# A change to a kernel

A Trainium2 kernel in raw Bass for eight cores. Each change is traced through the code before it is run; then its result is given, and at the end why.

## The inputs

From the reference program:

~~~python
D_MODEL = 1024
BATCH = 8
SEQ = 4096
DEPTH = 1
HEAD_DIM = 64
A_HEADS = D_MODEL // (2 * HEAD_DIM)
A_KV_HEADS = max(1, A_HEADS // 4)
A_WINDOW = 128
B_HEADS = D_MODEL // (2 * HEAD_DIM)
B_PATTERNS = ((128, 1), (512, 4), (2048, 16))
BLOCK = 128
ROPE_THETA = 10000.0
EPS = 1e-6
NEG = -1e30
A_WIDTH = A_HEADS * HEAD_DIM
A_KV_WIDTH = A_KV_HEADS * HEAD_DIM
B_WIDTH = B_HEADS * HEAD_DIM
MIX_WIDTH = A_WIDTH + B_WIDTH
IN_SPLITS = (A_WIDTH, A_KV_WIDTH, A_KV_WIDTH, A_WIDTH, B_WIDTH, B_WIDTH, B_WIDTH, B_WIDTH)
IN_WIDTH = sum(IN_SPLITS)
def setup_inputs(seed: int = 0) -> dict:
    key = jax.random.key(seed)
    ks = jax.random.split(key, 10)
    f32 = jnp.float32
    x = jax.random.normal(ks[0], (BATCH, SEQ, D_MODEL), f32)
    norm_gain = 1.0 + 0.1 * jax.random.normal(ks[1], (DEPTH, D_MODEL), f32)
    w_in = jax.random.normal(ks[2], (DEPTH, D_MODEL, IN_WIDTH), f32) * D_MODEL ** -0.5
    q_norm_a = 1.0 + 0.1 * jax.random.normal(ks[3], (DEPTH, HEAD_DIM), f32)
    k_norm_a = 1.0 + 0.1 * jax.random.normal(ks[4], (DEPTH, HEAD_DIM), f32)
    sinks_a = 0.5 * jax.random.normal(ks[5], (DEPTH, A_HEADS), f32)
    q_norm_b = 1.0 + 0.1 * jax.random.normal(ks[6], (DEPTH, HEAD_DIM), f32)
    k_norm_b = 1.0 + 0.1 * jax.random.normal(ks[7], (DEPTH, HEAD_DIM), f32)
    w_out = jax.random.normal(ks[8], (DEPTH, MIX_WIDTH, D_MODEL), f32) * MIX_WIDTH ** -0.5
    return {"x": x, "norm_gain": norm_gain, "w_in": w_in,
            "q_norm_a": q_norm_a, "k_norm_a": k_norm_a, "sinks_a": sinks_a,
            "q_norm_b": q_norm_b, "k_norm_b": k_norm_b, "w_out": w_out}
~~~

## The kernel

This version passes the check below. Parts that the changes do not touch are left out, as marked.

~~~python
import math
import numpy as np
import ml_dtypes
import concourse.bass as bass
import concourse.mybir as mybir
from collections import namedtuple
from contextlib import ExitStack
from concourse.bass_utils import run_bass_kernel_spmd
F32 = mybir.dt.float32
BF16 = mybir.dt.bfloat16
AF = mybir.ActivationFunctionType
ALU = mybir.AluOpType
S = 4096
D = 1024
E_IN = 3328
NCORES = 8
EPS = 1e-6
TB = 512
NTB = S // TB
NR, NA, NJJ = 4, 4, 32
C_QA, C_KA, C_VA, C_GA, C_QB, C_KB, C_VB, C_GB = 0, 512, 640, 768, 1280, 1792, 2304, 2816
QA, QB, KB = ([(_c + 128 * _i, _g, _k, _t + _i) for _i in range(4)]
              for _c, _g, _k, _t in ((C_QA, 0, "q", 0), (C_QB, 2, "q", 4), (C_KB, 3, "k", 1)))
QK = [(C_KA, 1, "k", 0), QA[0], QA[1], KB[0], QA[2], QA[3], KB[1], QB[0], QB[1], KB[2], QB[2], KB[3], QB[3]]
NQK = len(QK)
GATE = [C_GA + 128 * i for i in range(4)] + [C_GB + 128 * i for i in range(4)]
WCOLS = [512, 0, 1792, 256, 1280, 2048, 1536, 2304, 2560, 768, 1024, 2816, 3072]
def wblock(col):
    return next(i for i, a in enumerate(WCOLS) if a <= col < a + 256)
V_AFTER = {2: 0, 5: 1, 8: 2, 12: 3}
GROUPS = []
for _n in range(NTB):
    for _i in range(NQK):
        GROUPS.append((_n, "qk", _i))
        if _n and _i in V_AFTER:
            GROUPS.append((_n, "vb", V_AFTER[_i]))
    if _n == 0:
# ... lines 38 to 40 left out
NG = len(GROUPS) // NTB
def build_nc():
    nc = bass.Bass("TRN2", target_bir_lowering=False)
    dt = lambda name, shape, dtype, kind: nc.dram_tensor(name, shape, dtype, kind=kind).ap()
    x = dt("x", [S, D], F32, "ExternalInput")
    w_in = dt("w_in", [D, E_IN], F32, "ExternalInput")
    w_out = dt("w_out", [D, D], F32, "ExternalInput")
    gain_b = dt("gain_b", [128, D], F32, "ExternalInput")
    gvec = dt("gvec", [128, 4], F32, "ExternalInput")
    sinks_rep = dt("sinks_rep", [128, 4], F32, "ExternalInput")
    cosT = dt("cosT", [128, S], F32, "ExternalInput")
    sinT = dt("sinT", [128, S], F32, "ExternalInput")
    masks = dt("masks", [NMASK, 128, 2, 512], BF16, "ExternalInput")
    bones = dt("bones", [128, 128], BF16, "ExternalInput")
    rmat = dt("rmat", [128, 128], BF16, "ExternalInput")
    ident = dt("ident", [128, 128], BF16, "ExternalInput")
    out = dt("out", [S, D], F32, "ExternalOutput")
    QTs = dt("QTs", [8, 128, S], BF16, "Internal")
    KTs = dt("KTs", [5, 128, S], BF16, "Internal")
    GTs = dt("GTs", [8, 128, S], BF16, "Internal")
    VAs = dt("VAs", [S, 128], BF16, "Internal")
    VBs = dt("VBs", [S, 4, 128], BF16, "Internal")
    MTs = dt("MTs", [8, 128, S // 2], BF16, "Internal")
    with ExitStack() as ctx:
        sem = lambda n: ctx.enter_context(nc.semaphore(n))
        sems = lambda n, k: [sem(f"{n}{i}") for i in range(k)]
        sb = lambda n, s, d: ctx.enter_context(nc.sbuf_tensor(n, s, d))
        early = dict(Qc0=sb("Qc0", [128, S // NWIN], BF16), Kc0=sb("Kc0", [128, S], BF16),
                     Gc0=sb("Gc0", [128, S // NWIN], BF16), V1_0=sb("V1_0", [128, 17, 128], BF16),
                     mask_a=sb("mask_a", [128, 2, 512], BF16), ones_sb=sb("ones_sb", [128, 64], BF16),
                     sinkb=sb("sinkb", [128, 4], F32))
        with ExitStack() as c1:
            PB = projection_buffers(nc, c1)
        AB = attention_buffers(nc, ctx, early)
        OB = output_buffers(nc, ctx)
        OB.update(st_ps=AB["st_ps"], ol_ps=AB["ol_ps"], wo16=AB["wo16"], acc=AB["acc"], mixw=AB["mixw"])
        d_wo = sem("d_wo")
        P = project(nc, sem, sems, dict(x=x, w_in=w_in, gain_b=gain_b, gvec=gvec, cosT=cosT, sinT=sinT, bones=bones,
                                        rmat=rmat, ident=ident, QTs=QTs, KTs=KTs, GTs=GTs, VAs=VAs, VBs=VBs), PB)
        A = attend(nc, sem, sems, dict(masks=masks, sinks_rep=sinks_rep, w_out=w_out, QTs=QTs, KTs=KTs, GTs=GTs,
                                       VAs=VAs, VBs=VBs, MTs=MTs), AB, P, d_wo)
        O = output(nc, sem, sems, dict(x=x, MTs=MTs, out=out), OB, A, d_wo)
        def tensor(e):
            P["tensor"](e)
            A["tensor"](e)
            O["tensor"](e)
        def scalar(e):
            P["scalar"](e)
            A["scalar"](e)
            O["scalar"](e)
        def vector(e):
            P["vector"](e)
            A["vector"](e)
            O["vector"](e)
        def gpsimd(e):
            P["gpsimd"](e)
            A["gpsimd"](e)
        def sync(e):
            P["sync"](e, lambda: A["sync"](e, True))
            A["sync"](e, False)
            O["sync"](e)
# ... lines 102 to 108 left out
NXT, NCH, NSO, NSG, NPJ, NKP = 4, 5, 6, 4, 4, 2
def projection_buffers(nc, c1):
    sb = lambda n, s, d: c1.enter_context(nc.sbuf_tensor(n, s, d))
    with ExitStack() as c0:
        tr_ps = [c0.enter_context(nc.psum_tensor(f"tr_ps{i}", [128, 8, 128], BF16)) for i in range(4)]
    ps = lambda n, s: c1.enter_context(nc.psum_tensor(n, s, F32))
    return dict(
        w16=sb("w16", [128, 8, E_IN], BF16), gainb=sb("gainb", [128, D], F32), gv=sb("gv", [128, 4], F32),
        bones_sb=sb("bones_sb", [128, 128], BF16), rmat_sb=sb("rmat_sb", [128, 128], BF16),
# ... lines 118 to 132 left out
        ms_ps=[ps(f"ms_ps{i}", [128, TB]) for i in range(2)], rot_ps=[ps(f"rot_ps{i}", [128, TB]) for i in range(2)])
def project(nc, sem, sems, T, B):
    w16, gainb, gv, bones_sb, rmat_sb, ident_sb = (B[n] for n in ("w16", "gainb", "gv", "bones_sb", "rmat_sb", "ident_sb"))
    xt, xs16, junk16, ss, rstd, xsT = (B[n] for n in ("xt", "xs16", "junk16", "ss", "rstd", "xsT"))
# ... lines 137 to 150 left out
    def chain(n, i):
        return n * NQK + i
# ... lines 153 to 155 left out
    def wait_o16_free(e, k):
        if k >= NSO:
            if is_q(k - NSO):
                e.wait_ge(d_o16[k % NSO], 16 * qs_of_slot(k - NSO))
            else:
                e.wait_ge(s_kp, ks_upto(k - NSO))
# ... lines 162 to 164 left out
        n, kind, i = GROUPS[g - NPJ]
# ... lines 166 to 173 left out
    def pj(g):
        return pj_ps[g % NPJ]
    def wait_xsT(e, n):
        if n == 0:
            e.wait_ge(s_x0, 4)
        else:
            e.wait_ge(d_xsT[n % 2], 64 * ((n + 1) // 2))
    def load_x_tile(e, k):
        xv = T["x"].rearrange("(n j a r) d -> n r a j d", j=NJJ, a=NA, r=NR)
        for a in range(NA):
            e.dma_start(out=xt[k % NXT][32 * a:32 * a + 32, :], in_=xv[k // 4][k % 4][a]).then_inc(d_xt[k % NXT], 16)
    def stored(e, n):
        for s in range(NSO):
            e.wait_ge(d_o16[s], 16 * sum(is_q(k) for k in range(s, n * NQK, NSO)))
        for s in range(NKP):
            e.wait_ge(d_kp[s], 16 * len(range(s, ks_upto(n * NQK - 1), NKP)))
        for s in range(NSG):
            e.wait_ge(d_g16[s], 16 * len(range(s, n * 8, NSG)))
        for s in range(2):
            e.wait_ge(d_vst[s], 16 * 2 * n)
        e.wait_ge(d_vast, 16 * n)
    def tensor(e):
        def project_fm(n, g, col):
            wait_pj_free(e, g)
            wait_xsT(e, n)
            if n == 0:
                e.wait_ge(d_w[wblock(col)], 16)
            for dc in range(8):
                i = e.matmul(pj(g)[:], lhsT=w16[:, dc, col:col + 128], rhs=xsT[n % 2][:, dc, :],
                             start=(dc == 0), stop=(dc == 7))
            i.then_inc(s_pj, 1)
        def norm_and_rotate(k):
            e.wait_ge(s_sq, k + 1)
            if k >= 2:
                e.wait_ge(s_lnv, k - 1)
            e.matmul(ms_ps[k % 2][:], lhsT=bones_sb[:], rhs=sq16[k % NCH][:], start=True, stop=True).then_inc(s_ms, 1)
            e.wait_ge(s_qc, k + 1)
            if k >= 2:
                e.wait_ge(s_tb, k - 1)
            e.matmul(rot_ps[k % 2][:], lhsT=rmat_sb[:], rhs=qc16[k % NCH][:], start=True, stop=True).then_inc(s_rot, 1)
        def project_vb(n, g, j):
            wait_pj_free(e, g)
            if n == 0:
                e.wait_ge(d_w[wblock(C_VB)], 16)
                e.wait_ge(d_w[wblock(C_VB + 256)], 16)
            for dc in range(8):
                i = e.matmul(pj(g)[:], lhsT=xsT[n % 2][:, dc, j * 128:(j + 1) * 128], rhs=w16[:, dc, C_VB:C_VB + 512],
                             start=(dc == 0), stop=(dc == 7))
            i.then_inc(s_pj, 1)
        def project_va(n, g):
            wait_pj_free(e, g)
            for j in range(4):
                for dc in range(8):
                    i = e.matmul(pj(g)[:, 128 * j:128 * j + 128], lhsT=xsT[n % 2][:, dc, j * 128:(j + 1) * 128],
                                 rhs=w16[:, dc, C_VA:C_VA + 128], start=(dc == 0), stop=(dc == 7))
            i.then_inc(s_pj, 1)
        e.wait_ge(d_ident, 16)
        for j in range(4):
            e.wait_ge(s_xs16, j + 1)
            for c in range(8):
                i = e.transpose(out=tr_ps[j][:, c, :], in_=xs16[j][:, c * 128:(c + 1) * 128], identity=ident_sb[:])
            i.then_inc(s_tr, 1)
        for g, (n, kind, i) in enumerate(GROUPS):
            if kind == "qk":
                project_fm(n, g, QK[i][0])
            elif kind == "vb":
                project_vb(n, g, i)
            elif kind == "va":
                project_va(n, g)
            else:
                project_fm(n, g, GATE[i])
            if g and GROUPS[g - 1][1] == "qk":
                norm_and_rotate(chain(n, GROUPS[g - 1][2]))
    def scalar(e):
        def squares(k):
            e.wait_ge(d_xt[k % NXT], 64 * (k // NXT + 1))
            if k >= 1:
                e.wait_ge(s_ss, k)
            e.activation(out=junk16[:], in_=xt[k % NXT][:], func=AF.Square, accum_out=ss[:, k:k + 1]).then_inc(s_ss, 1)
        def rms(k0, k1):
            e.wait_ge(s_ss, k1)
            e.activation(out=rstd[:, k0:k1], in_=ss[:, k0:k1], func=AF.Ln, scale=1.0 / D, bias=EPS).then_inc(s_ln, k1 - k0)
            e.wait_ge(s_ln, k1)
            e.activation(out=rstd[:, k0:k1], in_=rstd[:, k0:k1], func=AF.Exp, scale=-0.5).then_inc(s_rs, k1 - k0)
# ... lines 258 to 281 left out
        def gate(n, g, gi):
            s = gi % NSG
            e.wait_ge(s_pj, g + 1)
            if n * 8 + gi >= NSG:
                e.wait_ge(d_g16[s], 16 * ((n * 8 + gi) // NSG))
            e.activation(out=g16[s][:], in_=pj(g)[:], func=AF.Silu).then_inc(s_g16, 1)
        def store_gate(n, gi):
            s = gi % NSG
            e.wait_ge(s_g16, n * 8 + gi + 1)
            e.dma_start(out=T["GTs"][gi][:, n * TB:(n + 1) * TB], in_=g16[s][:]).then_inc(d_g16[s], 16)
        def keep_turned(j):
            e.wait_ge(s_tr, j + 1)
            e.activation(out=xsT[0][:, :, j * 128:(j + 1) * 128], in_=tr_ps[j][:], func=AF.Copy).then_inc(s_x0, 1)
# ... lines 295 to 303 left out
        for g, (n, kind, i) in enumerate(GROUPS):
# ... lines 305 to 364 left out
        def copy_va(n, g):
            e.wait_ge(s_pj, g + 1)
            if n >= 1:
                e.wait_ge(d_vast, 16 * n)
            e.tensor_copy(out=vast[:], in_=pj(g)[:].rearrange("p (j e) -> p j e", j=4)).then_inc(s_va, 1)
        def keep_turned(j):
            e.wait_ge(s_tr, j + 1)
            e.tensor_copy(out=xsT[0][:, :, j * 128:(j + 1) * 128], in_=tr_ps[j][:]).then_inc(s_x0, 1)
# ... lines 373 to 378 left out
        for g, (n, kind, i) in enumerate(GROUPS):
# ... lines 380 to 397 left out
    def gpsimd(e):
        w_view = T["w_in"].rearrange("(c p) e -> p c e", p=128)
        def add(k):
            cs = k % NCH
            e.wait_ge(s_ta, k + 1)
            e.wait_ge(s_tb, k + 1)
            if k >= NCH:
                e.wait_ge(s_o16, k - NCH + 1)
            e.tensor_tensor(out=tc[cs][:], in0=ta[cs][:], in1=tb[cs][:], op=ALU.add).then_inc(s_tc, 1)
        def to_token_order(k):
            x = ks_upto(k) - 1
            e.wait_ge(s_o16, k + 1)
            if x >= NKP:
                e.wait_ge(d_kp[x % NKP], 16 * (x // NKP))
            e.tensor_copy(out=kp16[x % NKP][:].rearrange("p (j a r) -> p r a j", a=NA, r=NR),
                          in_=o16[k % NSO][:].rearrange("p (r a j) -> p r a j", a=NA, r=NR)).then_inc(s_kp, 1)
        for b, c in enumerate(WCOLS):
            if b == 1:
                e.wait_ge(d_xt[1], 64)
            e.dma_start(out=w16[:, :, c:c + 256], in_=w_view[:, :, c:c + 256]).then_inc(d_w[b], 16)
        for k in range(NTB * NQK):
            add(k)
            i = k % NQK
            for x in range(k - 4, k + 1) if i == NQK - 1 else (k - 4,):
                if i >= 4 and not is_q(x):
                    to_token_order(x)
    def sync(e, load_first_pair):
        vbv = T["VBs"].rearrange("(n j a r) m e -> n r a j m e", j=NJJ, a=NA, r=NR)
        vav = T["VAs"].rearrange("(n j a r) e -> n a j r e", j=NJJ, a=NA, r=NR)
        def load_x(k):
            if k >= NXT:
                e.wait_ge(s_xs16, k - NXT + 1)
            load_x_tile(e, k)
        def load_tables(n):
            if n >= 2:
                e.wait_ge(s_tb, (n - 1) * NQK)
            e.dma_start(out=cosb[n % 2][:], in_=T["cosT"][:, n * TB:(n + 1) * TB]).then_inc(d_cs[n % 2], 16)
            e.dma_start(out=sinb[n % 2][:], in_=T["sinT"][:, n * TB:(n + 1) * TB]).then_inc(d_cs[n % 2], 16)
        def store_qk(n, i):
            k = chain(n, i)
            cols = slice(n * TB, (n + 1) * TB)
            if is_q(k):
                e.wait_ge(s_o16, k + 1)
                e.dma_start(out=T["QTs"][QK[i][3]][:, cols], in_=o16[k % NSO][:]).then_inc(d_o16[k % NSO], 16)
            else:
                x = ks_upto(k) - 1
                e.wait_ge(s_kp, x + 1)
                e.dma_start(out=T["KTs"][QK[i][3]][:, cols], in_=kp16[x % NKP][:]).then_inc(d_kp[x % NKP], 16)
        def store_vb(n, j):
            k = n * 4 + j
            e.wait_ge(s_vb, k + 1)
            e.dma_start(out=vbv[n][j], in_=vst[k % 2][:]).then_inc(d_vst[k % 2], 16)
        def store_va(n):
            e.wait_ge(s_va, n + 1)
            e.dma_start(out=vav[n], in_=vast[:]).then_inc(d_vast, 16)
# ... lines 453 to 463 left out
        for n, kind, i in GROUPS:
            if kind == "qk":
# ... lines 466 to 472 left out
                if 0 < n < NTB - 1 and i in (3, 5, 7, 9):
                    turn_x(4 * (n + 1) + (i - 3) // 2)
                    if n + 2 < NTB:
                        load_x(4 * (n + 2) + (i - 3) // 2)
            elif kind == "vb":
                store_vb(n, i)
                if n == 0:
                    turn_x(4 + i)
                    load_x(8 + i)
            elif kind == "va":
                store_va(n)
            elif kind == "gate":
                if i == 0:
                    for x in range(NQK - 5, NQK):
                        store_qk(n, x)
                    if n == NTB - 2:
                        load_first_pair()
    return dict(tensor=tensor, scalar=scalar, vector=vector, gpsimd=gpsimd, sync=sync, stored=stored,
                s_pj=s_pj, s_g16=s_g16, s_lnv=s_lnv, s_tb=s_tb, s_va=s_va)
M_A1, M_B1, M_B4, M_B4F, M_B16, M_B16F = range(6)
NMASK = 6
LAG, NP = 3, 6
NWIN, NU = 2, 16
Job = namedtuple("Job", "u w c dil n r half mask col0 group first last")
Group = namedtuple("Group", "u w c kind n r last fin")
def make_jobs():
    jobs, groups = [], []
    for u in range(NU):
        w, c = u // 8, u % 8
        plans = []
        if c >= 4:
            for r in range(NR):
                plans.append(("res", 0, r, [(16, 0, r, h, M_B16, 0) for h in range(2)] if w else [(16, 0, r, 0, M_B16F, 0)]))
        for n in range(4 * w, 4 * w + 4):
            m1 = M_A1 if c < 4 else M_B1
            work = [(1, n, 0, h, m1, 128 if n == 0 and h == 0 else 0) for h in range(2)]
            if c >= 4:
                work += [(4, n, 0, h, M_B4, 0) for h in range(2)] if n else [(4, n, 0, 0, M_B4F, 0)]
            plans.append(("tok", n, 0, work))
        for kind, n, r, work in plans:
            for i, (dil, jn, jr, half, mask, col0) in enumerate(work):
                jobs.append(Job(u, w, c, dil, jn, jr, half, mask, col0, len(groups), i == 0, i == len(work) - 1))
            fin = sum(g.kind == "tok" for g in groups)
            groups.append(Group(u, w, c, kind, n, r, len(jobs) - 1, fin))
    return jobs, groups
JOBS, GROUPS_OUT = make_jobs()
NJ = len(JOBS)
ENDS = {g.last: i for i, g in enumerate(GROUPS_OUT)}
NFIN = sum(g.kind == "tok" for g in GROUPS_OUT)
UEND = [1 + max(k for k, j in enumerate(JOBS) if j.u == u) for u in range(NU)]
FEND = [4 * (u + 1) for u in range(NU)]
def attention_buffers(nc, ctx, E):
    sb = lambda n, s, d: ctx.enter_context(nc.sbuf_tensor(n, s, d))
    W = S // NWIN
    B = dict(E)
    B["Pb"] = [sb(f"Pb{i}", [128, 2, 512], BF16) for i in range(NP)]
    B["tot"] = [sb(f"tot{i}", [128, 2, TB], F32) for i in range(2)]
    B["Rt"] = [sb(f"Rt{i}", [128, TB], F32) for i in range(2)]
# ... lines 531 to 537 left out
    B["V16"] = [sb(f"V16_{i}", [128, 16, 2, 128], BF16) for i in range(2)]
    B["mask_b"] = sb("mask_b", [128, NMASK - 1, 2, 512], BF16)
    B["acc"] = sb("acc", [128, 2, W], F32)
    B["mixw"] = sb("mixw", [128, 8, W], BF16)
    B["wo16"] = sb("wo16", [128, 8, D], BF16)
    ps = lambda n: ctx.enter_context(nc.psum_tensor(n, [128, 2, 512], F32))
    B["st_ps"] = [ps(f"st_ps{i}") for i in range(2)]
    B["ol_ps"] = [ps(f"ol_ps{i}") for i in range(2)]
    return B
def attend(nc, sem, sems, T, B, P, d_wo):
    W = S // NWIN
    mask_a, mask_b, sinkb, ones_sb, wo16 = B["mask_a"], B["mask_b"], B["sinkb"], B["ones_sb"], B["wo16"]
    Qc, Kc, Gc, V1, V4, V16 = B["Qc"], B["Kc"], B["Gc"], B["V1"], B["V4"], B["V16"]
    Pb, acc, tot, Rt, M1, Mx, mixw, st_ps, ol_ps = (B[n] for n in ("Pb", "acc", "tot", "Rt", "M1", "Mx", "mixw", "st_ps", "ol_ps"))
    d_c2, d_mb = sem("d_c2"), sem("d_mb")
    d_q, d_k, d_g, d_mx = sems("d_q", 2), sems("d_k", 2), sems("d_g", 2), sems("d_mx", 2)
    d_v1, d_v4, d_v16 = sems("d_v1", 2), sems("d_v4", 2), sems("d_v16", 2)
    s_sink, s_ones = sem("s_sink"), sem("s_ones")
    s_st, s_exp, s_mask, s_pv = sem("s_st"), sem("s_exp"), sem("s_mask"), sem("s_pv")
    s_read = sem("s_read")
    s_ln, s_rec, s_m1, s_mg = sem("s_ln"), sem("s_rec"), sem("s_m1"), sem("s_mg")
    def b_groups(g):
        return sum(G.c >= 4 for G in GROUPS_OUT[:g])
    def wait_banks_free(e, g):
        if g < 2:
            return
        if GROUPS_OUT[g - 2].c >= 4:
            e.wait_ge(s_read, b_groups(g - 1))
        else:
            e.wait_ge(s_m1, GROUPS_OUT[g - 2].fin + 1)
    def tensor(e):
        def scores(k):
            J = JOBS[k]
            sl, st = J.u % 2, st_ps[k % 2]
            if k == 0:
                e.wait_ge(P["s_g16"], 8 * NTB)
            if k == 0 or JOBS[k - 1].u != J.u:
                e.wait_ge(d_k[sl], 16 * sum(2 if v % 8 < 4 else 1 for v in range(sl, J.u + 1, 2)))
                e.wait_ge(d_q[sl], 16 * (J.u // 2 + 1))
            if k >= 2:
                e.wait_ge(s_exp, k - 1)
            tokens = lambda t: t.rearrange("p (n q j) -> p n q j", q=16, j=NJJ)
            quarter = lambda t: t.rearrange("p (n r i) -> p n r i", r=NR, i=128)
            def qk(t0, queries, col, width):
                for h in range(2):
                    p = slice(64 * h, 64 * h + 64)
                    i = e.matmul(st[:, h, col:col + width], lhsT=Kc[sl][p, t0:t0 + 127 * J.dil + 1:J.dil],
                                 rhs=queries(Qc[sl][p, :]), start=True, stop=True)
                return i
            nq = J.n - 4 * J.w
            if J.dil == 1:
                def run(kb, qb, m, col):
                    return qk(TB * J.n + 128 * kb, lambda t: tokens(t)[:, nq, :, 8 * qb:8 * (qb + m)], col, 128 * m)
                b0 = 2 * J.half
                if J.col0 == 0:
                    run(b0 - 1, b0, 1, 0)
                run(b0, b0, 2, 128)
                i = run(b0 + 1, b0 + 1, 1, 384)
            elif J.dil == 4:
                def res(n, r, col):
                    return qk(TB * n + r, lambda t: quarter(t)[:, nq, r, :], col, 128)
                if J.mask == M_B4F:
                    for r in range(NR):
                        i = res(J.n, r, 128 * r)
                else:
                    for x in range(2):
                        res(J.n - 1, 2 * J.half + x, 256 * x)
                        i = res(J.n, 2 * J.half + x, 256 * x + 128)
            else:
                def res16(w, a, col):
                    return qk(W * w + 4 * a + J.r, lambda t: tokens(t)[:, :, 4 * J.r + a, :], col, 128)
                if J.mask == M_B16F:
                    for a in range(NA):
                        i = res16(0, a, 128 * a)
                else:
                    for x in range(2):
                        res16(J.w - 1, 2 * J.half + x, 256 * x)
                        i = res16(J.w, 2 * J.half + x, 256 * x + 128)
            i.then_inc(s_st, 1)
        def values(k):
            J = JOBS[k]
            sl, pb, ol = J.u % 2, Pb[k % NP], ol_ps[J.group % 2]
            first_of_unit = k == 0 or JOBS[k - 1].u != J.u
            e.wait_ge(s_mask, k + 1)
            if J.dil == 16 and first_of_unit:
                e.wait_ge(d_v16[sl], 256 * sum(v % 8 >= 4 for v in range(sl, J.u + 1, 2)))
            if J.dil == 1 and J.half == 0 and J.n == 4 * J.w:
                e.wait_ge(d_v1[sl], 16 * (J.u // 2 + 1))
            if J.dil == 4 and J.half == 0 and J.n == 4 * J.w:
                e.wait_ge(d_v4[sl], 64 * sum(v % 8 >= 4 for v in range(sl, J.u + 1, 2)))
            if k == 0:
                e.wait_ge(s_ones, 1)
                e.wait_ge(P["s_lnv"], NTB * NQK)
                e.wait_ge(P["s_tb"], NTB * NQK)
                e.wait_ge(P["s_va"], NTB)
            if J.first:
                wait_banks_free(e, J.group)
            def pv(v, col, width, at):
                begin = J.first and col == J.col0
                for t in range(2):
                    for h in range(2):
                        p = slice(64 * h, 64 * h + 64)
                        i = e.matmul(at(ol[p, t, :]), lhsT=ones_sb[:] if t else v[h], rhs=pb[:, h, col:col + width],
                                     start=begin, stop=J.last and col + width == 512, skip_group_check=True)
                return i
            def heads(tile):
                if J.c < 4:
                    kv = J.c // 2
                    return [tile[:, 64 * kv:64 * kv + 64]] * 2
                return [tile[:, 0:64], tile[:, 64:128]]
            if J.dil == 1:
                def run(kb, qb, m, col):
                    tile = heads(V1[sl][:, 4 * (J.n - 4 * J.w) + kb + 1, :])
                    return pv(tile, col, 128 * m,
                              lambda t: t.rearrange("p (q j) -> p q j", j=NJJ)[:, :, 8 * qb:8 * (qb + m)])
                b0 = 2 * J.half
                if J.col0 == 0:
                    run(b0 - 1, b0, 1, 0)
                run(b0, b0, 2, 128)
                i = run(b0 + 1, b0 + 1, 1, 384)
            elif J.dil == 4:
                def res(n, r, col):
                    tile = heads(V4[sl][:, r, n - 4 * J.w + 1, :])
                    return pv(tile, col, 128, lambda t: t[:, 128 * r:128 * r + 128])
                if J.mask == M_B4F:
                    for r in range(NR):
                        i = res(J.n, r, 128 * r)
                else:
                    for x in range(2):
                        res(J.n - 1, 2 * J.half + x, 256 * x)
                        i = res(J.n, 2 * J.half + x, 256 * x + 128)
            else:
                def res16(w, a, col):
                    tile = heads(V16[sl][:, 4 * a + J.r, w, :])
                    return pv(tile, col, 128,
                              lambda t: t.rearrange("p (n a j) -> p n a j", a=NA, j=NJJ)[:, :, a, :])
                if J.mask == M_B16F:
                    for a in range(NA):
                        i = res16(0, a, 128 * a)
                else:
                    for x in range(2):
                        a = 2 * J.half + x
                        res16(J.w - 1, a, 256 * x)
                        i = res16(J.w, a, 256 * x + 128)
            i.then_inc(s_pv, 1)
        for k in range(NJ + LAG):
            if k < NJ:
                scores(k)
            if k >= LAG:
                values(k - LAG)
    ended = lambda k, before: ENDS.get(k - LAG - before)
    def scalar(e):
        e.wait_ge(d_c2, 32)
        e.activation(out=sinkb[:], in_=sinkb[:], func=AF.Exp).then_inc(s_sink, 1)
        e.wait_ge(s_sink, 1)
        def exponentials(k):
            J = JOBS[k]
            e.wait_ge(s_st, k + 1)
            if k >= NP:
                e.wait_ge(s_pv, k - NP + 1)
            e.activation(out=Pb[k % NP][:, :, J.col0:], in_=st_ps[k % 2][:, :, J.col0:], func=AF.Exp).then_inc(s_exp, 1)
        def reciprocal(g):
            G = GROUPS_OUT[g]
            f = G.fin
            if f >= 2:
                e.wait_ge(s_m1, f - 1)
            if G.c < 4:
                e.wait_ge(s_pv, G.last + 1)
                e.activation(out=Rt[f % 2][:], in_=ol_ps[g % 2][:, 1, :], func=AF.Ln,
                             bias=sinkb[:, G.c:G.c + 1]).then_inc(s_ln, 1)
            else:
                e.wait_ge(s_read, b_groups(g + 1))
                e.activation(out=Rt[f % 2][:], in_=tot[f % 2][:, 1, :], func=AF.Ln).then_inc(s_ln, 1)
            e.wait_ge(s_ln, f + 1)
            e.activation(out=Rt[f % 2][:], in_=Rt[f % 2][:], func=AF.Exp, scale=-1.0).then_inc(s_rec, 1)
        for k in range(NJ + LAG + 3):
            if k < NJ:
                exponentials(k)
            g = ended(k, 2)
            if g is not None and GROUPS_OUT[g].kind == "tok" and GROUPS_OUT[g].c >= 4:
                reciprocal(g)
            g = ended(k, 0)
            if g is not None and GROUPS_OUT[g].c < 4:
                reciprocal(g)
    def vector(e):
        def mask(k):
            J = JOBS[k]
            if k == 0:
                e.wait_ge(d_c2, 32)
            if J.c >= 4:
                e.wait_ge(d_mb, 16)
            e.wait_ge(s_exp, k + 1)
            m = mask_a[:] if J.mask == M_A1 else mask_b[:, J.mask - 1]
            e.tensor_tensor(out=Pb[k % NP][:, :, J.col0:], in0=Pb[k % NP][:, :, J.col0:],
                            in1=m[:, :, J.col0:], op=ALU.mult).then_inc(s_mask, 1)
        def keep_residues(g):
            G = GROUPS_OUT[g]
            e.wait_ge(s_pv, G.last + 1)
            if b_groups(g):
                e.wait_ge(s_read, b_groups(g))
            dst = acc[:].rearrange("p t (n r i) -> p t n r i", r=NR, i=128)[:, :, :, G.r, :]
            src = ol_ps[g % 2][:].rearrange("p t (n i) -> p t n i", i=128)
            e.tensor_copy(out=dst, in_=src).then_inc(s_read, 1)
        def add_residues(g):
            G = GROUPS_OUT[g]
            f, nq = G.fin, G.n - 4 * G.w
            e.wait_ge(s_pv, G.last + 1)
            e.wait_ge(s_read, b_groups(g))
            if f >= 2:
                e.wait_ge(s_m1, f - 1)
            e.tensor_tensor(out=tot[f % 2][:], in0=ol_ps[g % 2][:], in1=acc[:, :, TB * nq:TB * nq + TB],
                            op=ALU.add).then_inc(s_read, 1)
        def divide(g):
            G = GROUPS_OUT[g]
            f = G.fin
            e.wait_ge(s_rec, f + 1)
            if f >= 2:
                e.wait_ge(s_mg, f - 1)
            num = ol_ps[g % 2][:, 0, :] if G.c < 4 else tot[f % 2][:, 0, :]
            e.tensor_tensor(out=M1[f % 2][:], in0=num, in1=Rt[f % 2][:], op=ALU.mult).then_inc(s_m1, 1)
        for k in range(NJ + LAG + 4):
            if k < NJ:
                mask(k)
            g = ended(k, 3)
            if g is not None and GROUPS_OUT[g].kind == "tok" and GROUPS_OUT[g].c >= 4:
                divide(g)
            g = ended(k, 1)
            if g is not None and GROUPS_OUT[g].c < 4:
                divide(g)
            g = ended(k, 0)
            if g is not None and GROUPS_OUT[g].kind == "res":
                keep_residues(g)
            elif g is not None and GROUPS_OUT[g].c >= 4:
                add_residues(g)
    def gpsimd(e):
        e.memset(ones_sb[:], 1.0).then_inc(s_ones, 1)
        wo_view = T["w_out"].rearrange("(c p) e -> p c e", p=128)
        for G in GROUPS_OUT:
            if G.kind == "res":
                continue
            f, b, nq = G.fin, G.fin % 2, G.n - 4 * G.w
            if f == 8:
                P["stored"](e, NTB)
                e.wait_ge(P["s_pj"], NG * NTB)
            if 8 <= f < 16:
                e.dma_start(out=wo16[:, f - 8, :], in_=wo_view[:, f - 8, :]).then_inc(d_wo, 16)
            e.wait_ge(s_m1, f + 1)
            e.wait_ge(d_g[G.u % 2], 16 * (G.u // 2 + 1))
            if G.w == 0:
                if f >= 2:
                    e.wait_ge(d_mx[b], 16 * (f // 2))
                e.tensor_tensor(out=Mx[b][:], in0=M1[b][:], in1=Gc[G.u % 2][:, TB * nq:TB * nq + TB], op=ALU.mult).then_inc(s_mg, 1)
                e.wait_ge(s_mg, f + 1)
                e.dma_start(out=T["MTs"][G.c][:, TB * G.n:TB * G.n + TB], in_=Mx[b][:]).then_inc(d_mx[b], 16)
            else:
                e.tensor_tensor(out=mixw[:, G.c, TB * nq:TB * nq + TB], in0=M1[b][:], in1=Gc[G.u % 2][:, TB * nq:TB * nq + TB],
                                op=ALU.mult).then_inc(s_mg, 1)
        for b in range(2):
            e.wait_ge(d_mx[b], 16 * (NFIN // 4))
    def mixed(e, n):
        f = FEND[8 * (n // 4) + 6] + n % 4
        if n < NTB // 2:
            e.wait_ge(d_mx[f % 2], 16 * (f // 2 + 1))
        else:
            e.wait_ge(s_mg, f + 1)
    def done(e, b):
        if b < 2:
            e.wait_ge(s_exp, NJ)
        else:
            e.wait_ge(s_read, b_groups(len(GROUPS_OUT)))
    def sync(e, first):
        v_rows = lambda m: T["VBs"][:, m - 1, :] if m else T["VAs"]
        def load_keys_and_queries(u):
            w, c, sl = u // 8, u % 8, u % 2
            if u >= 2:
                e.wait_ge(s_st, UEND[u - 2])
            k0 = 0 if w == 0 or c >= 4 else W - TB
            ks = slice(k0, W * (w + 1))
            if c < 4:
                src = T["KTs"][0][64 * (c // 2):64 * (c // 2) + 64, ks]
                e.dma_start(out=Kc[sl][0:64, ks], in_=src).then_inc(d_k[sl], 16)
                e.dma_start(out=Kc[sl][64:128, ks], in_=src).then_inc(d_k[sl], 16)
            else:
                e.dma_start(out=Kc[sl][:, ks], in_=T["KTs"][c - 3][:, ks]).then_inc(d_k[sl], 16)
            e.dma_start(out=Qc[sl][:], in_=T["QTs"][c][:, W * w:W * w + W]).then_inc(d_q[sl], 16)
        def load_values(u):
            w, c, sl = u // 8, u % 8, u % 2
            m = 0 if c < 4 else c - 3
            if u >= 2:
                e.wait_ge(s_pv, UEND[u - 2])
            t1, n1 = (W * w - 128, 17) if w else (0, 16)
            if c >= 4:
                keys = v_rows(m)[0:W * (w + 1), :].rearrange("(b i r) e -> r i b e", i=128, r=16)
                for r in range(16):
                    e.dma_start(out=V16[sl][:, r, 0:w + 1, :], in_=keys[r]).then_inc(d_v16[sl], 16)
            e.dma_start(out=V1[sl][:, 17 - n1:, :],
                        in_=v_rows(m)[t1:W * (w + 1), :].rearrange("(b i) e -> i b e", i=128)).then_inc(d_v1[sl], 16)
            if c >= 4:
                t4, n4 = (W - TB, 5) if w else (0, 4)
                keys = v_rows(m)[t4:W * (w + 1), :].rearrange("(b i r) e -> r i b e", i=128, r=4)
                for r in range(4):
                    e.dma_start(out=V4[sl][:, r, 5 - n4:, :], in_=keys[r]).then_inc(d_v4[sl], 16)
        def load_gates(u):
            if u >= 2:
                e.wait_ge(s_mg, FEND[u - 2])
            e.dma_start(out=Gc[u % 2][:], in_=T["GTs"][u % 8][:, W * (u // 8):W * (u // 8) + W]).then_inc(d_g[u % 2], 16)
        if first:
            P["stored"](e, NTB // 2)
            e.dma_start(out=mask_a[:], in_=T["masks"][M_A1]).then_inc(d_c2, 16)
            e.dma_start(out=sinkb[:], in_=T["sinks_rep"]).then_inc(d_c2, 16)
            load_keys_and_queries(0)
            load_values(0)
            load_gates(0)
            return
        e.wait_ge(P["s_pj"], NG * NTB)
        for u in range(1, NU):
            load_keys_and_queries(u)
            load_values(u)
            load_gates(u)
            if u == 1:
                P["stored"](e, NTB)
                e.dma_start(out=mask_b[:], in_=T["masks"][1:].rearrange("m p h f -> p m h f")).then_inc(d_mb, 16)
    return dict(tensor=tensor, scalar=scalar, vector=vector, gpsimd=gpsimd, sync=sync, mixed=mixed, done=done)
def output_buffers(nc, ctx):
    sb = lambda n, s, d: ctx.enter_context(nc.sbuf_tensor(n, s, d))
    return dict(mt=[sb(f"mt{i}", [128, 8, TB], BF16) for i in range(2)],
                x3=[sb(f"x3_{i}", [128, D], F32) for i in range(NX)])
NX = 4
def output(nc, sem, sems, T, B, A, d_wo):
    NT = 4 * NTB
    mt, x3, wo16, mixw = B["mt"], B["x3"], B["wo16"], B["mixw"]
    o3 = [B["acc"][:].rearrange("p t (i d) -> p (t i) d", d=D)[:, i, :] for i in range(4)]
    op_ps = B["st_ps"] + B["ol_ps"]
    d_mt, d_x3, d_o3 = sems("d_mt", 2), sems("d_x3", NX), sems("d_o3", 4)
    s_op, s_o3 = sem("s_op"), sem("s_o3")
    def tensor(e):
        e.wait_ge(d_wo, 8 * 16)
        for k in range(NT):
            n, j, pb = k // 4, k % 4, op_ps[k % 4]
            if n < NTB // 2:
                e.wait_ge(d_mt[n % 2], 16 * (n // 2 + 1))
            else:
                A["mixed"](e, n)
            rows = mt[n % 2][:, :, j * 128:(j + 1) * 128] if n < NTB // 2 else mixw[:, :, (4 * (n - NTB // 2) + j) * 128:][:, :, :128]
            if k < 4:
                A["done"](e, k)
            else:
                e.wait_ge(s_o3, k - 3)
            for half in range(2):
                for cc in range(8):
                    i = e.matmul(pb[:, half, :], lhsT=rows[:, cc, :],
                                 rhs=wo16[:, cc, 512 * half:512 * half + 512], start=(cc == 0), stop=(cc == 7))
            i.then_inc(s_op, 1)
    def vector(e):
        for k in range(NT):
            e.wait_ge(s_op, k + 1)
            e.wait_ge(d_x3[k % NX], 64 * (k // NX + 1))
            if k >= 4:
                e.wait_ge(d_o3[k % 4], 64 * (k // 4))
            e.tensor_tensor(out=o3[k % 4].rearrange("p (t d) -> p t d", t=2), in0=op_ps[k % 4][:],
                            in1=x3[k % NX][:].rearrange("p (t d) -> p t d", t=2), op=ALU.add).then_inc(s_o3, 1)
    def scalar(e):
        ov = T["out"].rearrange("(n j a r) d -> n r a j d", j=NJJ, a=NA, r=NR)
        for k in range(NT):
            e.wait_ge(s_o3, k + 1)
            for a in range(NA):
                e.dma_start(out=ov[k // 4][k % 4][a], in_=o3[k % 4][32 * a:32 * a + 32, :]).then_inc(d_o3[k % 4], 16)
        for s in range(4):
            e.wait_ge(d_o3[s], 64 * (NT // 4))
    def sync(e):
        xv = T["x"].rearrange("(n j a r) d -> n r a j d", j=NJJ, a=NA, r=NR)
        mt_view = T["MTs"].rearrange("c p t -> p c t")
        def load_mt(n):
            A["mixed"](e, n)
            if n >= 2:
                e.wait_ge(s_op, 4 * (n - 1))
            e.dma_start(out=mt[n % 2][:], in_=mt_view[:, :, n * TB:(n + 1) * TB]).then_inc(d_mt[n % 2], 16)
        def load_x(k):
            if k >= NX:
                e.wait_ge(s_o3, k - NX + 1)
            for a in range(NA):
                e.dma_start(out=x3[k % NX][32 * a:32 * a + 32, :], in_=xv[k // 4][k % 4][a]).then_inc(d_x3[k % NX], 16)
        load_mt(0)
        for k in range(NX):
            load_x(k)
        for n in range(NTB):
            if n + 1 < NTB // 2:
                load_mt(n + 1)
            for j in range(4):
                k = n * 4 + j
                if k + NX < NT:
                    load_x(k + NX)
    return dict(tensor=tensor, scalar=scalar, vector=vector, sync=sync)
_NC_CACHE = {}
def token_order():
    n, r, a, j = np.meshgrid(np.arange(NTB), np.arange(NR), np.arange(NA), np.arange(NJJ), indexing="ij")
    return (TB * n + 16 * j + 4 * a + r).reshape(-1)
def _consts():
    half = 32
    inv = (np.float32(10000.0) ** (-np.arange(half, dtype=np.float32) / np.float32(half))).astype(np.float32)
    pos = token_order().astype(np.float32)
    ang = (pos[:, None] * inv[None, :]).astype(np.float32)
# ... lines 940 to 944 left out
    bf = ml_dtypes.bfloat16
    tok = token_order().reshape(NTB, NR * NA, NJJ)
    runs = lambda n, b, m=1: tok[n, :, 8 * b:8 * (b + m)].reshape(-1)
    keys = lambda t0, dil=1: t0 + dil * np.arange(128)
    def seen(k, q, dil, reach):
        d = q[None, :] - k[:, None]
        return ((d >= 0) & (d <= reach * dil) & (d % dil == 0)).astype(np.float32)
    def row(reach):
        return np.concatenate([seen(keys(384), runs(1, 0), 1, reach), seen(keys(512), runs(1, 0, 2), 1, reach),
                               seen(keys(640), runs(1, 1), 1, reach)], axis=1)
    q4, q16 = tok[1].reshape(NR, -1)[0], tok[4:8, 0].reshape(-1)
    prev4, diag4 = seen(keys(0, 4), q4, 4, 128), seen(keys(512, 4), q4, 4, 128)
    prev16, diag16 = seen(keys(0, 16), q16, 16, 128), seen(keys(2048, 16), q16, 16, 128)
    tiles = {M_A1: row(127), M_B1: row(128), M_B4: np.concatenate([prev4, diag4] * 2, axis=1),
             M_B4F: np.concatenate([diag4] * 4, axis=1), M_B16: np.concatenate([prev16, diag16] * 2, axis=1),
             M_B16F: np.concatenate([diag16] * 4, axis=1)}
    masks = np.stack([np.stack([tiles[i], tiles[i]], axis=1) for i in range(NMASK)]).astype(bf)
    head = np.arange(128) // 64
    bones = ((head[:, None] == head[None, :]).astype(np.float32) / 64.0).astype(bf)
# ... lines 964 to 970 left out
    rmat = rmat.astype(bf)
    return dict(cosT=cosT, sinT=sinT, masks=masks, bones=bones, rmat=rmat, ident=np.eye(128, dtype=np.float32).astype(bf))
def kernel(x, norm_gain, w_in, q_norm_a, k_norm_a, sinks_a, q_norm_b, k_norm_b, w_out):
    x = np.asarray(x, dtype=np.float32)
# ... lines 975 to 980 left out
    gvec = np.stack([np.tile(f32(q_norm_a).reshape(64), 2), np.tile(f32(k_norm_a).reshape(64), 2),
                     np.tile(f32(q_norm_b).reshape(64), 2), np.tile(f32(k_norm_b).reshape(64), 2)], axis=1)
    sinks_rep = np.ascontiguousarray(np.repeat(f32(sinks_a).reshape(4, 2).T, 64, axis=0))
# ... lines 984 to 989 left out
~~~

## The check

Each version is built for the chip and then run in the instruction-level simulator with its race detector on. The run must end, and the outputs must be finite and agree with the reference within bounds. A version can fail by a data race, a semaphore race, a deadlock, NaN or inf, wrong values, a read of memory that it has not written, or a refusal by the build. The simulator fills memory that was never written with NaN and refuses most reads of bytes that still belong to an earlier tile. The race detector takes semaphore waits and drains, with what follows from them, as order. Queue order serves between TensorE's matmuls and transposes, except in the row-tile case below; on another engine it does not order a compute instruction's write after an earlier compute instruction's read, whatever the distance. It also counts as data races, when nothing orders them, two engines on one PSUM bank and 32-partition quadrant, reads included; two matmuls from different row tiles of one tiling mode into one bank and quadrant; and two Pool instructions in which different Q7 cores both read or both write the same 16 partitions, the cores being counted from each operand's start partition. A wait on an engine's compute instruction covers its earlier compute instructions. Most reads of SBUF or PSUM bytes last written under another tensor's name are refused, padding included.

## Change 1, to the kernel above

~~~diff
--- before.py
+++ after.py
@@ -77,9 +77,12 @@
         d_wo = sem("d_wo")
         P = project(nc, sem, sems, dict(x=x, w_in=w_in, gain_b=gain_b, gvec=gvec, cosT=cosT, sinT=sinT, bones=bones,
                                         rmat=rmat, ident=ident, QTs=QTs, KTs=KTs, GTs=GTs, VAs=VAs, VBs=VBs), PB)
-        A = attend(nc, sem, sems, dict(masks=masks, sinks_rep=sinks_rep, w_out=w_out, QTs=QTs, KTs=KTs, GTs=GTs,
-                                       VAs=VAs, VBs=VBs, MTs=MTs), AB, P, d_wo)
-        O = output(nc, sem, sems, dict(x=x, MTs=MTs, out=out), OB, A, d_wo)
+        OS = dict(d_mt=sems("d_mt", 2), d_x3=sems("d_x3", NX), d_o3=sems("d_o3", 4), s_op=sem("s_op"), s_o3=sem("s_o3"),
+                  d_xo=sems("d_xo", NX), s_pc=sem("s_pc"), s_xa=sem("s_xa"))
+        AB.update(mt=OB["mt"], x3=OB["x3"])
+        A = attend(nc, sem, sems, dict(x=x, out=out, masks=masks, sinks_rep=sinks_rep, w_out=w_out, QTs=QTs, KTs=KTs, GTs=GTs,
+                                       VAs=VAs, VBs=VBs, MTs=MTs), AB, P, OS, d_wo)
+        O = output(nc, sem, sems, dict(x=x, MTs=MTs, out=out), OB, A, OS, d_wo)
         def tensor(e):
             P["tensor"](e)
             A["tensor"](e)
@@ -518,6 +521,9 @@
 JOBS, GROUPS_OUT = make_jobs()
 NJ = len(JOBS)
 ENDS = {g.last: i for i, g in enumerate(GROUPS_OUT)}
+HOSTS = [G for G in GROUPS_OUT if G.w and G.c >= 4 and G.kind == "tok"]
+NPIECE = len(HOSTS)
+PIECE = {G.last - 2 + part: (q, part) for q, G in enumerate(HOSTS) for part in range(2)}
 NFIN = sum(g.kind == "tok" for g in GROUPS_OUT)
 UEND = [1 + max(k for k, j in enumerate(JOBS) if j.u == u) for u in range(NU)]
 FEND = [4 * (u + 1) for u in range(NU)]
@@ -544,11 +550,13 @@
     B["st_ps"] = [ps(f"st_ps{i}") for i in range(2)]
     B["ol_ps"] = [ps(f"ol_ps{i}") for i in range(2)]
     return B
-def attend(nc, sem, sems, T, B, P, d_wo):
+def attend(nc, sem, sems, T, B, P, OS, d_wo):
     W = S // NWIN
     mask_a, mask_b, sinkb, ones_sb, wo16 = B["mask_a"], B["mask_b"], B["sinkb"], B["ones_sb"], B["wo16"]
     Qc, Kc, Gc, V1, V4, V16 = B["Qc"], B["Kc"], B["Gc"], B["V1"], B["V4"], B["V16"]
     Pb, acc, tot, Rt, M1, Mx, mixw, st_ps, ol_ps = (B[n] for n in ("Pb", "acc", "tot", "Rt", "M1", "Mx", "mixw", "st_ps", "ol_ps"))
+    mt, x3 = B["mt"], B["x3"]
+    d_mt, d_x3, d_xo, s_pc, s_xa = (OS[n] for n in ("d_mt", "d_x3", "d_xo", "s_pc", "s_xa"))
     d_c2, d_mb = sem("d_c2"), sem("d_mb")
     d_q, d_k, d_g, d_mx = sems("d_q", 2), sems("d_k", 2), sems("d_g", 2), sems("d_mx", 2)
     d_v1, d_v4, d_v16 = sems("d_v1", 2), sems("d_v4", 2), sems("d_v16", 2)
@@ -632,6 +640,8 @@
                 e.wait_ge(P["s_va"], NTB)
             if J.first:
                 wait_banks_free(e, J.group)
+                if GROUPS_OUT[J.group - 1] in HOSTS:
+                    e.wait_ge(s_xa, HOSTS.index(GROUPS_OUT[J.group - 1]) + 1)
             def pv(v, col, width, at):
                 begin = J.first and col == J.col0
                 for t in range(2):
@@ -680,11 +690,26 @@
                         res16(J.w - 1, a, 256 * x)
                         i = res16(J.w, a, 256 * x + 128)
             i.then_inc(s_pv, 1)
+        def piece(q, part, g):
+            t = q // 2
+            n, j = t // 4, t % 4
+            if part == 0:
+                wait_banks_free(e, g + 1)
+                e.wait_ge(d_mt[n % 2], 16 * (n // 2 + 1))
+                if q == 0:
+                    e.wait_ge(d_wo, 8 * 16)
+            for cc in range(4 * part, 4 * part + 4):
+                i = e.matmul(ol_ps[(g + 1) % 2][:, 0, :], lhsT=mt[n % 2][:, cc, 128 * j:128 * j + 128],
+                             rhs=wo16[:, cc, 512 * (q % 2):512 * (q % 2) + 512], start=(cc == 0), stop=(cc == 7))
+            if part == 1:
+                i.then_inc(s_pc, 1)
         for k in range(NJ + LAG):
             if k < NJ:
                 scores(k)
             if k >= LAG:
                 values(k - LAG)
+            if k - LAG in PIECE:
+                piece(*PIECE[k - LAG], JOBS[k - LAG].group)
     ended = lambda k, before: ENDS.get(k - LAG - before)
     def scalar(e):
         e.wait_ge(d_c2, 32)
@@ -755,6 +780,12 @@
                 e.wait_ge(s_mg, f - 1)
             num = ol_ps[g % 2][:, 0, :] if G.c < 4 else tot[f % 2][:, 0, :]
             e.tensor_tensor(out=M1[f % 2][:], in0=num, in1=Rt[f % 2][:], op=ALU.mult).then_inc(s_m1, 1)
+        def add_x(q, g):
+            t, half = q // 2, q % 2
+            e.wait_ge(s_pc, q + 1)
+            e.wait_ge(d_x3[t % NX], 64 * (t // NX + 1))
+            rows = x3[t % NX][:, 512 * half:512 * half + 512]
+            e.tensor_tensor(out=rows, in0=ol_ps[(g + 1) % 2][:, 0, :], in1=rows, op=ALU.add).then_inc(s_xa, 1)
         for k in range(NJ + LAG + 4):
             if k < NJ:
                 mask(k)
@@ -769,12 +800,20 @@
                 keep_residues(g)
             elif g is not None and GROUPS_OUT[g].c >= 4:
                 add_residues(g)
+            if PIECE.get(k - LAG, (0, 0))[1] == 1:
+                add_x(PIECE[k - LAG][0], JOBS[k - LAG].group)
     def gpsimd(e):
         e.memset(ones_sb[:], 1.0).then_inc(s_ones, 1)
         wo_view = T["w_out"].rearrange("(c p) e -> p c e", p=128)
+        ov = T["out"].rearrange("(n j a r) d -> n r a j d", j=NJJ, a=NA, r=NR)
         for G in GROUPS_OUT:
             if G.kind == "res":
                 continue
+            if G in HOSTS and HOSTS.index(G) % 2:
+                t = HOSTS.index(G) // 2
+                e.wait_ge(s_xa, 2 * t + 2)
+                for a in range(NA):
+                    e.dma_start(out=ov[t // 4][t % 4][a], in_=x3[t % NX][32 * a:32 * a + 32, :]).then_inc(d_xo[t % NX], 16)
             f, b, nq = G.fin, G.fin % 2, G.n - 4 * G.w
             if f == 8:
                 P["stored"](e, NTB)
@@ -794,6 +833,8 @@
                                 op=ALU.mult).then_inc(s_mg, 1)
         for b in range(2):
             e.wait_ge(d_mx[b], 16 * (NFIN // 4))
+        for s in range(NX):
+            e.wait_ge(d_xo[s], 64 * len(range(s, NPIECE // 2, NX)))
     def mixed(e, n):
         f = FEND[8 * (n // 4) + 6] + n % 4
         if n < NTB // 2:
@@ -805,6 +846,7 @@
             e.wait_ge(s_exp, NJ)
         else:
             e.wait_ge(s_read, b_groups(len(GROUPS_OUT)))
+            e.wait_ge(s_xa, NPIECE)
     def sync(e, first):
         v_rows = lambda m: T["VBs"][:, m - 1, :] if m else T["VAs"]
         def load_keys_and_queries(u):
@@ -841,6 +883,12 @@
             if u >= 2:
                 e.wait_ge(s_mg, FEND[u - 2])
             e.dma_start(out=Gc[u % 2][:], in_=T["GTs"][u % 8][:, W * (u // 8):W * (u // 8) + W]).then_inc(d_g[u % 2], 16)
+        def load_x(t):
+            xv = T["x"].rearrange("(n j a r) d -> n r a j d", j=NJJ, a=NA, r=NR)
+            if t >= NX:
+                e.wait_ge(d_xo[t % NX], 64 * (t // NX))
+            for a in range(NA):
+                e.dma_start(out=x3[t % NX][32 * a:32 * a + 32, :], in_=xv[t // 4][t % 4][a]).then_inc(d_x3[t % NX], 16)
         if first:
             P["stored"](e, NTB // 2)
             e.dma_start(out=mask_a[:], in_=T["masks"][M_A1]).then_inc(d_c2, 16)
@@ -854,6 +902,16 @@
             load_keys_and_queries(u)
             load_values(u)
             load_gates(u)
+            if u == 11:
+                mt_view = T["MTs"].rearrange("c p t -> p c t")
+                for n in range(2):
+                    mixed(e, n)
+                    e.dma_start(out=mt[n][:], in_=mt_view[:, :, n * TB:(n + 1) * TB]).then_inc(d_mt[n], 16)
+                for t in range(NX):
+                    load_x(t)
+            if u >= 14:
+                for t in (2 * u - 24, 2 * u - 23):
+                    load_x(t)
             if u == 1:
                 P["stored"](e, NTB)
                 e.dma_start(out=mask_b[:], in_=T["masks"][1:].rearrange("m p h f -> p m h f")).then_inc(d_mb, 16)
@@ -863,70 +921,64 @@
     return dict(mt=[sb(f"mt{i}", [128, 8, TB], BF16) for i in range(2)],
                 x3=[sb(f"x3_{i}", [128, D], F32) for i in range(NX)])
 NX = 4
-def output(nc, sem, sems, T, B, A, d_wo):
-    NT = 4 * NTB
+def output(nc, sem, sems, T, B, A, OS, d_wo):
+    NT, T0 = 4 * NTB, NPIECE // 2
     mt, x3, wo16, mixw = B["mt"], B["x3"], B["wo16"], B["mixw"]
     o3 = [B["acc"][:].rearrange("p t (i d) -> p (t i) d", d=D)[:, i, :] for i in range(4)]
     op_ps = B["st_ps"] + B["ol_ps"]
-    d_mt, d_x3, d_o3 = sems("d_mt", 2), sems("d_x3", NX), sems("d_o3", 4)
-    s_op, s_o3 = sem("s_op"), sem("s_o3")
+    d_mt, d_x3, d_o3, d_xo, s_op, s_o3, s_pc = (OS[n] for n in ("d_mt", "d_x3", "d_o3", "d_xo", "s_op", "s_o3", "s_pc"))
     def tensor(e):
-        e.wait_ge(d_wo, 8 * 16)
-        for k in range(NT):
+        for k in range(T0, NT):
             n, j, pb = k // 4, k % 4, op_ps[k % 4]
             if n < NTB // 2:
                 e.wait_ge(d_mt[n % 2], 16 * (n // 2 + 1))
+                rows = mt[n % 2][:, :, j * 128:(j + 1) * 128]
             else:
                 A["mixed"](e, n)
-            rows = mt[n % 2][:, :, j * 128:(j + 1) * 128] if n < NTB // 2 else mixw[:, :, (4 * (n - NTB // 2) + j) * 128:][:, :, :128]
-            if k < 4:
-                A["done"](e, k)
+                rows = mixw[:, :, (4 * (n - NTB // 2) + j) * 128:][:, :, :128]
+            if k < T0 + 4:
+                A["done"](e, k % 4)
             else:
-                e.wait_ge(s_o3, k - 3)
+                e.wait_ge(s_o3, k - T0 - 3)
             for half in range(2):
                 for cc in range(8):
                     i = e.matmul(pb[:, half, :], lhsT=rows[:, cc, :],
                                  rhs=wo16[:, cc, 512 * half:512 * half + 512], start=(cc == 0), stop=(cc == 7))
             i.then_inc(s_op, 1)
     def vector(e):
-        for k in range(NT):
-            e.wait_ge(s_op, k + 1)
+        for k in range(T0, NT):
+            e.wait_ge(s_op, k - T0 + 1)
             e.wait_ge(d_x3[k % NX], 64 * (k // NX + 1))
-            if k >= 4:
-                e.wait_ge(d_o3[k % 4], 64 * (k // 4))
+            if k >= T0 + 4:
+                e.wait_ge(d_o3[k % 4], 64 * ((k - T0) // 4))
             e.tensor_tensor(out=o3[k % 4].rearrange("p (t d) -> p t d", t=2), in0=op_ps[k % 4][:],
                             in1=x3[k % NX][:].rearrange("p (t d) -> p t d", t=2), op=ALU.add).then_inc(s_o3, 1)
     def scalar(e):
         ov = T["out"].rearrange("(n j a r) d -> n r a j d", j=NJJ, a=NA, r=NR)
-        for k in range(NT):
-            e.wait_ge(s_o3, k + 1)
+        for k in range(T0, NT):
+            e.wait_ge(s_o3, k - T0 + 1)
             for a in range(NA):
                 e.dma_start(out=ov[k // 4][k % 4][a], in_=o3[k % 4][32 * a:32 * a + 32, :]).then_inc(d_o3[k % 4], 16)
         for s in range(4):
-            e.wait_ge(d_o3[s], 64 * (NT // 4))
+            e.wait_ge(d_o3[s], 64 * ((NT - T0) // 4))
     def sync(e):
         xv = T["x"].rearrange("(n j a r) d -> n r a j d", j=NJJ, a=NA, r=NR)
         mt_view = T["MTs"].rearrange("c p t -> p c t")
         def load_mt(n):
+            e.wait_ge(s_pc, 8 * (n - 1))
             A["mixed"](e, n)
-            if n >= 2:
-                e.wait_ge(s_op, 4 * (n - 1))
             e.dma_start(out=mt[n % 2][:], in_=mt_view[:, :, n * TB:(n + 1) * TB]).then_inc(d_mt[n % 2], 16)
         def load_x(k):
-            if k >= NX:
-                e.wait_ge(s_o3, k - NX + 1)
+            if k < T0 + NX:
+                e.wait_ge(d_xo[k % NX], 64 * (k // NX))
+            else:
+                e.wait_ge(s_o3, k - T0 - NX + 1)
             for a in range(NA):
                 e.dma_start(out=x3[k % NX][32 * a:32 * a + 32, :], in_=xv[k // 4][k % 4][a]).then_inc(d_x3[k % NX], 16)
-        load_mt(0)
-        for k in range(NX):
+        load_mt(2)
+        load_mt(3)
+        for k in range(T0, NT):
             load_x(k)
-        for n in range(NTB):
-            if n + 1 < NTB // 2:
-                load_mt(n + 1)
-            for j in range(4):
-                k = n * 4 + j
-                if k + NX < NT:
-                    load_x(k + NX)
     return dict(tensor=tensor, scalar=scalar, vector=vector, sync=sync)
 _NC_CACHE = {}
 def token_order():
~~~

### Trace

1. The diff, hunk by hunk.
- `build_nc`: makes `OS` (d_mt 2, d_x3 4, d_o3 4, s_op, s_o3, and new d_xo 4, s_pc, s_xa), puts `mt` and `x3` into AB, passes `x`, `out` and `OS` on.
- Module level: `HOSTS`, `NPIECE`, `PIECE` from GROUPS_OUT.
- `attend` head: unpacks the new buffers and semaphores.
- `values`: at a group's first job, a wait on `s_xa` indexed through `GROUPS_OUT[J.group - 1]`.
- `piece` and its call: four matmuls per part into `ol_ps[(g + 1) % 2][:, 0, :]`, increment on `s_pc`.
- `add_x` on Vector: PSUM plus x3 back into x3, increment on `s_xa`.
- Pool: stores of x3 to `out` on `d_xo`, and a tail wait.
- `done`: adds `s_xa >= NPIECE`.
- Sync in `attend`: loads of `mt` at u = 11, and of x3 at u = 11, 14, 15.
- `output`: starts at T0 = NPIECE // 2, counts shifted, loads reordered.

2. Numbers. Units with w = 1 and c >= 4 are u = 12 to 15. Each has four "res" groups of two jobs and then four "tok" groups of four jobs. So HOSTS has 16 entries, NPIECE = 16, T0 = 8. For a host of jobs last-3 to last, part 0 follows `values(last-2)` and part 1 follows `values(last-1)`. Sixteen halves cover token tiles 0 to 7, that is n = 0 and 1, which are the `mt` slots loaded at u = 11. These counts agree.

3. Names and legality. `NX` is defined below `build_nc`, but is read only when `build_nc` runs. `T["x"]` and `T["out"]` are in the new dict. `add_x` runs on Vector with one PSUM input and one SBUF input, and writes fp32 to SBUF; the Trainium skill's PSUM page permits one PSUM tensor input for that engine. The Pool additions are DMAs from SBUF, with no PSUM operand. Six semaphores are new; the printed lists do not come near the 256 on the core, of which some are reserved, although the `project` list is left out.

4. Bank reuse by a piece. Question: does the piece overwrite sums that group g-1 still needs? `wait_banks_free(e, g + 1)` looks at group g-1, which has c >= 4 (for the first host of a unit it is the res group r = 3 of the same unit), and waits `s_read >= b_groups(g)`. That covers `keep_residues` or `add_residues` of g-1, and `divide` then reads `tot`, not `ol_ps`. The bank is free.

5. Reuse after a piece. Group g+1 starts on the same bank, so `add_x(q)` must have read it. The lines now read:
`if J.first:`
`wait_banks_free(e, J.group)`
`if GROUPS_OUT[J.group - 1] in HOSTS:`
`e.wait_ge(s_xa, HOSTS.index(GROUPS_OUT[J.group - 1]) + 1)`
Middle trip: the second tok group of u = 12 has the first host before it, index 0, wait 1. `add_x(0)` increments `s_xa` on Vector at k-LAG = last-1 of that host, needing only `s_pc >= 1`, from a piece that Tensor has already issued. That trip proceeds.

6. First trip: J = JOBS[0] is u = 0, c = 0, n = 0, half 0; `len(groups)` was 0 when it was made, so `J.group` = 0, and `J.first` is true because i == 0. Then `J.group - 1` is -1, and `GROUPS_OUT[-1]` is the last group in Python. `wait_banks_free(e, 0)` returns at `if g < 2`, but the new test carries no such guard. What is the last group? u = 15 gives w = 1, c = 7, and its plans end with `("tok", 7, 0, work)`. So GROUPS_OUT[-1] has w = 1, c = 7, kind "tok": the condition of HOSTS holds. Its index is 15, since HOSTS keeps the order. The wait placed on Tensor in `values(0)` is therefore `s_xa >= 16`.

7. Can anything bring `s_xa` to 16 before then? The only printed increment is `.then_inc(s_xa, 1)` in `add_x`. It follows `e.wait_ge(s_pc, q + 1)`, and `s_pc` is incremented only in `piece` part 1 on Tensor. All sixteen pieces are called in Tensor's loop for jobs of units 12 to 15, long after `values(0)` in the same instruction stream. `OS` makes `s_xa` fresh, and no printed line passes it to another incrementer; `P` does not receive `OS`. So Tensor waits for sixteen increments that need Tensor's own later matmuls. This is a closed cycle, on every schedule.

8. How far the rest gets. Tensor issues `scores(0)` to `scores(3)`; the first `values` call is at loop k = 3, after `scores(3)`, and `values(0)` then stops. Scalar can exponentiate jobs 0 to 3 and then waits on `s_st`; in addition `reciprocal(0)` needs `s_pv`. Vector masks jobs 0 to 3 and waits. Pool waits on `s_m1 >= 1`. Sync may go on to u = 2, where `e.wait_ge(s_st, UEND[0])` stops it. No engine is left that can raise `s_xa`. The projection phase before this is untouched by the diff.

9. Remaining places, briefly. The x3 slots: `load_x(4)` at u = 14 waits `d_xo[0] >= 64`, which the store of tile 0 gives after host 1 in unit 12; tiles 6 and 7 at u = 15 wait for stores from unit 13. No second cycle there.
`load_mt(2)` waits `s_pc >= 8`, the end of n = 0, and `load_mt(3)` waits 16.
In `output`, k = 8 to 11 reload x3 after `d_xo >= 128`, and Vector waits `d_x3 >= 192`; both agree with three loads per slot. The `d_o3` total is 64 * 6 for 24 tiles.

10. Could something fail before the cycle? New instructions are all downstream of it, among them pieces, `add_x`, the `mt` and x3 loads at u = 11, Pool stores at hosts. None of them executes, so no race or unread byte among them can come first. A build refusal would need a rule broken by the new operands, and step 3 found none. The left-out lines of `attention_buffers` and `build_nc` were not altered, and no buffer is added or enlarged, so space is unchanged.

11. Weighing. The one certain fault is the negative index: the first group's `GROUPS_OUT[-1]` is a host, so Tensor waits at `values(0)` for `s_xa >= 16` while only its own later work can supply it. The forecast is a hang at the start of attention.

Verdict before the run: it deadlocks (chance of passing: 2 in 100).

### Result

The version deadlocked.

~~~text
DeadlockException: Deadlock detected!
simulate(): machine quiescent with 5 timeline(s) still parked — deadlock:
  Core 0: ACT waits for PE, PE waits for DVE, DVE waits for ACT.
  Core 0: ACT is stuck at I-10560 (EventSemaphore, just before kernel.py:723): s_st (Sem197) is 4 and must be >= 5. PE I-3008 (Matmult, kernel.py:592) would add 1, but comes 15 instructions after I-2993, where PE is stuck; 231 more instructions would add to it.
  Core 0: PE is stuck at I-2993 (EventSemaphore, just before kernel.py:650): s_xa (Sem178) is 0 and must be >= 16. DVE I-13610 (TensorTensor, kernel.py:788) would add 1, but comes 657 instructions after I-12953, where DVE is stuck; 15 more instructions would add to it.
  Core 0: DVE is stuck at I-12953 (EventSemaphore, just before kernel.py:756): s_exp (Sem198) is 4 and must be >= 5. ACT I-10561 (Activation, kernel.py:723) would add 1, but comes 1 instruction after I-10560, where ACT is stuck; 231 more instructions would add to it.
  Core 0: PL is stuck at I-14688 (EventSemaphore, just before kernel.py:828): s_m1 (Sem204) is 0 and must be >= 1. DVE I-12958 (TensorTensor, kernel.py:782) would add 1, but comes 5 instructions after I-12953, where DVE is stuck; 63 more instructions would add to it.
  Core 0: SP is stuck at I-15617 (EventSemaphore, just before kernel.py:860): s_st (Sem197) is 4 and must be >= 8. PE I-3008 (Matmult, kernel.py:592) would add 1, but comes 15 instructions after I-2993, where PE is stuck; 231 more instructions would add to it.
~~~

## Trying a fix

Step 6 found this fault: for job 0, `GROUPS_OUT[J.group - 1]` indexes -1, the last host, so PE at kernel.py:650 needs `s_xa` >= 16 and finds 0, closing step 7's cycle. The repair must exempt group 0 alone. No other printed index has this slip.

~~~diff
--- before.py
+++ after.py
@@ -641,5 +641,5 @@
             if J.first:
                 wait_banks_free(e, J.group)
-                if GROUPS_OUT[J.group - 1] in HOSTS:
+                if J.group and GROUPS_OUT[J.group - 1] in HOSTS:
                     e.wait_ge(s_xa, HOSTS.index(GROUPS_OUT[J.group - 1]) + 1)
             def pv(v, col, width, at):
~~~

Group 0 has no predecessor, so it needs no `s_xa` wait; every group after a host keeps its wait, whose increment comes from an already issued piece. The new risk is that pieces, `add_x`, early loads and Pool stores now run for the first time. Their counts agree: 16 pieces, two early stores per x3 slot, output from tile 8. Bank and buffer reuse appear ordered, so a pass is likely. Chance of passing: 90 in 100.

The patched version passed the check.

The run confirms that the added condition removes the hang and that the early pieces, `add_x`, loads and stores then pass; it shows nothing of a chip, on which the patched version was not run. The patch cures the fault. It gives up no overlap and no part of the change, since group 0 follows no piece and every wait after a host stays. The code shows no other place to mend. The `s_xa` increment that the try ascribes to a piece comes from `add_x` on Vector, which follows the piece and also waits for its x3 load.

## Why change 1 failed

The deciding rule comes from the code: in Python an index of -1 selects the last entry, so a test on the previous group needs a guard for group 0. Before the change, the only look back at an earlier group here was inside `wait_banks_free`, behind its own guard, `if g < 2`; that guard does not cover the new test. A chip would hang too (not run): Tensor waits on a semaphore that Vector raises only after Tensor's own later pieces. The Trainium skill's page "Debugging Trainium Hangs" names unsatisfiable semaphore waits as a cause.

The trace in hindsight. Step 6 decided it, by reading `GROUPS_OUT[-1]` as host 15; step 7 closed the cycle. The stops foreseen in step 8 match the message.

Step 5 is false in "needing only `s_pc >= 1`": `add_x(0)` also waits for `d_x3[0]` >= 64, from `e.wait_ge(d_x3[t % NX], 64 * (t // NX + 1))`.

The counts in step 9 hold on recount: 128, 192 and 64 * 6 for 24 tiles. The patched version, which differs by one condition, settles in the simulator the bank reuse of steps 4 and 5 and the slot loads of step 9. No deciding step rested on a left-out line (step 3 says that the `project` list is not printed); the trace named no second fault, and the run showed none.

To carry over. Where a change adds a wait keyed on the previous entry of a list, evaluate it for entry 0: an index of -1 selects the last entry, and the wait may then need work that the same engine issues much later.
